# A change to a kernel

A Trainium2 kernel in raw Bass. Each change is traced through the code before it is run; then its result is given, and at the end why.

## The inputs

From the reference program:

~~~python
D_MODEL = 1024
BATCH = 1
SEQ = 1024
DEPTH = 2
CHUNK = 64
N_META = 16
N_A_LAYERS = DEPTH // 2
N_B_LAYERS = DEPTH - N_A_LAYERS
GDN_HEADS = 8
GDN_HEAD_DIM = 128
GDN_WIDTH = GDN_HEADS * GDN_HEAD_DIM
CONV_WIDTH = 4
SB_HEADS = 16
SB_HEAD_DIM = 64
SB_WIDTH = SB_HEADS * SB_HEAD_DIM
SB_BLOCK = 128
D_FF = -(-(8 * D_MODEL) // (3 * 256)) * 256
GDN_IN_COLS = 4 * GDN_WIDTH + 2 * GDN_HEADS
EPS = 1e-6
kernel_name = "yoco_gdn_stickbreaking_hybrid"
_drawn_inputs = setup_inputs
def setup_inputs(seed: int = 0) -> dict:
    key = jax.random.key(seed)
    ks = jax.random.split(key, 20)
    f32 = jnp.float32
    dense = lambda k, shape, fan_in: jax.random.normal(k, shape, f32) * (fan_in ** -0.5)
    gain = lambda k, shape: 1.0 + 0.02 * jax.random.normal(k, shape, f32)
    dt = jnp.exp(jax.random.uniform(ks[5], (N_A_LAYERS, GDN_HEADS), f32, math.log(1e-3), math.log(1e-1)))
    return {
        "x": jax.random.normal(ks[0], (BATCH, SEQ, D_MODEL), f32),
        "meta_tokens": jax.random.normal(ks[1], (N_META, D_MODEL), f32),
        "gdn_norm_g": gain(ks[2], (N_A_LAYERS, D_MODEL)),
        "gdn_w_in": dense(ks[3], (N_A_LAYERS, D_MODEL, GDN_IN_COLS), D_MODEL),
        "gdn_conv_w": dense(ks[4], (N_A_LAYERS, CONV_WIDTH, 3 * GDN_WIDTH), CONV_WIDTH),
        "gdn_a_log": jnp.log(jax.random.uniform(ks[6], (N_A_LAYERS, GDN_HEADS), f32, 1.0, 16.0)),
        "gdn_dt_bias": dt + jnp.log(-jnp.expm1(-dt)),
        "gdn_onorm_g": gain(ks[7], (N_A_LAYERS, GDN_HEAD_DIM)),
        "gdn_w_out": dense(ks[8], (N_A_LAYERS, GDN_WIDTH, D_MODEL), GDN_WIDTH),
        "kv_norm_g": gain(ks[9], (D_MODEL,)),
        "w_kv": dense(ks[10], (D_MODEL, 2 * SB_WIDTH), D_MODEL),
        "sb_norm_g": gain(ks[11], (N_B_LAYERS, D_MODEL)),
        "sb_w_q": dense(ks[12], (N_B_LAYERS, D_MODEL, SB_WIDTH), D_MODEL),
        "sb_w_o": dense(ks[13], (N_B_LAYERS, SB_WIDTH, D_MODEL), SB_WIDTH),
        "ffn_norm_g": gain(ks[14], (DEPTH, D_MODEL)),
        "ffn_w_gate_up": dense(ks[15], (DEPTH, D_MODEL, 2 * D_FF), D_MODEL),
        "ffn_w_down": dense(ks[16], (DEPTH, D_FF, D_MODEL), D_FF),
        "final_norm_g": gain(ks[17], (D_MODEL,)),
    }
def setup_inputs(seed=0):
    import zlib
    import numpy as np
    out = dict(_drawn_inputs(seed))
    spreads = {}
    factors = {'gdn_onorm_g': 4.438,
     'kv_norm_g': 5.395,
     'sb_norm_g': 8.0,
     'ffn_norm_g': 3.021,
     'final_norm_g': 2.872}
    for name, (base, spread) in spreads.items():
        noise = np.random.default_rng([zlib.crc32(name.encode()), seed]).standard_normal(out[name].shape)
        drawn = base * np.exp(spread * noise) if base else spread * noise
        out[name] = __import__('jax').numpy.asarray(drawn.astype(out[name].dtype))
    for name, factor in factors.items():
        out[name] = (out[name] * factor).astype(out[name].dtype)
    return out
~~~

## The kernel

This version passes the check below. Parts that the changes do not touch are left out, as marked.

~~~python
import concourse.bass as bass
from concourse import mybir
from contextlib import ExitStack
F32 = mybir.dt.float32
F32R = mybir.dt.float32r
BF16 = mybir.dt.bfloat16
ALU = mybir.AluOpType
ACT = mybir.ActivationFunctionType
D = 1024
KT = D // 128
SEQ = 1024
META = 16
L = SEQ + META
# ... lines 14 to 16 left out
C = 104
NC = L // C
HG = 4
GW = HG * C
# ... lines 21 to 25 left out
LOG_EXP = "natural_log_exp_and_others"
QB = SEQ // 128
PAIRS = 8
ALL_CH = [(0, 348), (348, 346), (694, 346)]
# ... lines 30 to 37 left out
        self.mm0 = prev.mm0 + prev.mm if prev else 0
# ... lines 39 to 42 left out
P_IN = Phase(32, 4, ALL_CH, None)
P_GO = Phase(8, 4, ALL_CH, P_IN)
P_KV = Phase(16, 4, ALL_CH, P_GO)
P_Q = Phase(8, 4, SEQ_CH, P_KV)
P_O = Phase(8, 4, SEQ_CH, P_Q)
TAKEN0 = {P_IN: 6, P_GO: 102, P_KV: 126, P_Q: 174, P_O: 190}
SMALL = 15
# ... lines 50 to 83 left out
GP = 2 * FG
DOWN_K = [(0, 4), (4, 4), (8, 3)]
NP = GP + 4 * len(DOWN_K)
# ... lines 87 to 142 left out
def trunk(nc, x, meta_tokens, gdn_norm_g, gdn_w_in, gdn_conv_w, gdn_a_log, gdn_dt_bias, gdn_onorm_g,
# ... lines 144 to 164 left out
    with ctx:
# ... lines 166 to 175 left out
        class Mill:
# ... lines 177 to 183 left out
            def weight_block(self, p, i):
                kn, raw = tiles_of(p), self.RAW[p % 2]
# ... lines 186 to 289 left out
        with ExitStack() as a:
            def over_x(name, shape, dt=F32):
                return a.enter_context(nc.sbuf_tensor(name, shape, dt))
            with ExitStack() as b:
                xin = b.enter_context(nc.sbuf_tensor("xin", [128, 9, D], F32))
                prow = b.enter_context(nc.sbuf_tensor("prow", [128, 128], F32))
                prow2 = b.enter_context(nc.sbuf_tensor("prow2", [24, 128], F32))
                sqx = b.enter_context(nc.sbuf_tensor("sqx", [128, D], F32))
# ... lines 298 to 307 stand in the diff
                gts = b.enter_context(nc.sbuf_tensor("gts", [C, NC, 8], F32))
                gT = b.enter_context(nc.sbuf_tensor("gT", [8 * NC, C], F32))
            with ExitStack() as b:
                raw45 = [b.enter_context(nc.sbuf_tensor(f"raw{s}", [128, D], F32)) for s in (4, 5)]
            WL45 = [over_x(f"WL{s}", [128, D], F32R) for s in (4, 5)]
            WH45 = [over_x(f"WH{s}", [128, D], F32R) for s in (4, 5)]
# ... lines 314 to 317 left out
            with ExitStack() as b:
                b.enter_context(nc.sbuf_tensor("sqb_pad", [128, 64], F32))
                sqb = b.enter_context(nc.sbuf_tensor("sqb", [128, 2, KT, 348], F32))
        with ExitStack() as a:
# ... lines 322 to 346 left out
        with ExitStack() as a:
# ... lines 348 to 350 left out
        with ExitStack() as a:
            def gdn_const(name, shape, dt=F32):
                return a.enter_context(nc.sbuf_tensor(name, shape, dt))
            tri = gdn_const("tri", [C, C])
            negm = gdn_const("negm", [C, C])
            lvl = gdn_const("lvl", [C, LEVELS, C])
            ab = gdn_const("ab", [C, NC, 16])
            sm = gdn_const("sm", [C, NC, 40])
            wab = gdn_const("wab", [128, KT, 32])
# ... lines 360 to 365 stand in the diff
            def key_query(tag):
                return ([att(f"KL{tag}{i}", [128, L], F32R) for i in range(2)],
# ... lines 368 to 386 left out
        with ExitStack() as a:
            def core(name, shape, dt=F32):
# ... lines 389 to 404 stand in the diff
            U[1] = pair("U1", [C, GW])
            attn[1] = pair("attn1", [C, GW])
            Qd[1] = pair("Qd1", [128, GW])
            Kd[1] = pair("Kd1", [C, 512])
            M = pair("M", [C, GW])
            TX = pair("TX", [128, TXW])
            X5 = pair("X5", [C, 256])
            MB = pair("MB", [C, 256])
            Ru = pair("Ru", [C, 512])
            S = pair("S", [128, 512])
# ... lines 415 to 428 stand in the diff
        raw_in = [sem(f"raw_in{s}") for s in range(4)]
        raw_in += [None, None] + raw_in
        w_gain, w_hi, w_lo, mm_chunk, taken = (sem(n) for n in ("w_gain", "w_hi", "w_lo", "mm_chunk", "taken"))
# ... lines 432 to 438 left out
        ab_in, ab_h, ab_l, ab_mm, ab_cp, sml = (sem(n) for n in (
            "ab_in", "ab_h", "ab_l", "ab_mm", "ab_cp", "sml"))
        conv = sem("conv")
        ob = sem("ob")
        stored = [sem("stored0"), sem("stored1")]
# ... lines 444 to 450 left out
        cs = {}
# ... lines 452 to 455 left out
        c_load, c_loadv, c_gb, c_gs, c_gate, c_s0, x_hi, x_lo, x_lp = (sem(n) for n in (
# ... lines 457 to 496 left out
        (t_vload, t_hi, t_lo, t_zero, t_z, t_kp, t_km, t_p, t_tr, t_ca, t_pv, t_ot, t_oh, t_ol) = (
            sem(f"t_{n}") for n in "vload hi lo zero z kp km p tr ca pv ot oh ol".split())
# ... lines 499 to 516 left out
        def weights_of(ph, j):
            w = {P_GO: w_go, P_KV: w_kvv, P_Q: w_q, P_O: w_o}[ph]
            return w[:, :, ds(j * 128, 128)]
        def slot3(t):
            return t[:, :].rearrange("p (k n) -> p k n", k=KT)
# ... lines 522 to 527 stand in the diff
        PLACE = {P_GO: {lc: i for i, lc in enumerate(GO_ORDER)},
                 P_O: {(l, ch): 2 * l + ch for l in range(8) for ch in range(2)}}
        X_GROUP = [0, 0, 1, 1, 2, 2, 2, 3, 3]
# ... lines 531 to 534 left out
        def _(sp):
            def in_weight(j):
                h, s = IN_JOBS[j]
                sp.dma_start(slot3(raw[j % 4]), w_in[:, :, h * 128 + s * D:h * 128 + s * D + 128]).then_inc(raw_in[j % 4], 16)
# ... lines 539 to 549 left out
            sp.dma_start(wab[:, :, 0:16], w_in[:, :, 4 * D:4 * D + 16]).then_inc(ab_in, 16)
            sp.dma_start(alog[:, :], gdn_a_log[0:1, :].broadcast_to([C, 8])).then_inc(c_dt, 16)
            sp.dma_start(dtb[:, :], gdn_dt_bias[0:1, :].broadcast_to([C, 8])).then_inc(c_dt, 16)
            for j in range(4, 4 * GH):
                sp.wait_ge(mm_chunk, OPENED[j - 4, 2] if j < 6 else 3 * (j - 3))
                in_weight(j)
                if j == 12:
                    sp.wait_ge(sml, SMALL)
                    sp.dma_start(s_g.rearrange("c h j -> (c h) j"), gT[:, :]).then_inc(c_gs, 16)
                if j == 30:
                    sp.wait_ge(c_gs, 16)
                    sp.dma_start(gBc[:, :, :], s_g[0:1].broadcast_to([128, 8, C])).then_inc(c_gb, 16)
                    for b in range(2):
# ... lines 563 to 573 stand in the diff
            for c in range(1, NC):
                for g in range(2):
                    sp.wait_ge(cs["eg"][g], c)
# ... lines 577 to 586 left out
                    gate_load(c - 2)
            gate_load(NC - 2)
            for g in range(2):
                sp.wait_ge(cs["up"][g], NC - 1)
                sp.wait_ge(cs["r"][g], NC - 1)
                sp.wait_ge(cs["att"][g], NC)
                sp.wait_ge(cs["ks"][g], NC - 1)
                sp.wait_ge(cs["lt"][g], 6 * (NC - 1))
            def weight(ph, l):
                s = 6 + l % 4 if ph in (P_KV, P_Q) else l % 4
                sp.dma_start(slot3(raw[s]), weights_of(ph, l)).then_inc(raw_in[s], 16)
            def plain(ph, first):
                for l in range(first, ph.jobs):
                    sp.wait_ge(mm_chunk, ph.mm0 + ph.nch * (l - 3))
# ... lines 601 to 631 left out
            def loads(m):
                for p in range(NP):
                    if p % 2 == 0 and 2 <= p <= GP:
                        keep_rest(m, p // 2 - 1)
                    chunk = (p + 1 - GP) // 4 if p + 1 >= GP and (p + 1 - GP) % 4 == 0 and p + 1 < NP else None
# ... lines 637 to 649 left out
            for l in range(4, P_GO.jobs):
                sp.wait_ge(mm_chunk, P_GO.mm0 + max(PLACE[P_GO][l - 4, ch] for ch in range(3)) + 1)
# ... lines 652 to 664 left out
            for l in range(4):
                sp.wait_ge(mm_chunk, P_Q.mm0 - 3 * (3 - l))
                weight(P_Q, l)
            def load_pair(j):
                KL, KH, QS = keys_of(j)
                for b in range(2):
                    head = slice(64 * b, 64 * b + 64)
                    for half in range(2):
                        rows = slice(64 * half, 64 * half + 64)
                        sp.dma_start(KL[b][rows, :].bitcast(F32), s_kl[j, head]).then_inc(t_load[b], 16)
                        sp.dma_start(QS[b][rows, :].bitcast(F32), (s_qh, s_ql)[half][j, head]).then_inc(t_load[b], 16)
                        sp.dma_start(KH[b][rows, :].bitcast(F32), s_kh[j, head]).then_inc(t_load[b], 16)
            def load_v(j):
                sp.dma_start(dvT_of(j)[:, :], s_dv[j]).then_inc(t_vload, 16)
            for l in range(4, P_Q.jobs):
                sp.wait_ge(mm_chunk, P_Q.mm0 + P_Q.nch * (l - 3))
                weight(P_Q, l)
                if l == 5:
                    sp.wait_ge(stored[0], stored_by(16))
                    load_pair(0)
                    load_v(0)
            sp.wait_ge(mm_chunk, P_O.mm0)
            for j in range(1, PAIRS):
                sp.wait_ge(stored[j % 2], stored_by(16 + j))
# ... lines 689 to 699 left out
            sp.wait_ge(mm_chunk, P_O.mm0 + 1)
# ... lines 701 to 705 left out
            sp.dma_start(gB1[:, :], final_norm_g.rearrange("(a n) -> a n", a=1).broadcast_to([128, D])).then_inc(c_dt, 16)
# ... lines 707 to 711 left out
            for b in range(2):
                sp.wait_ge(stored[b], stored_by(22 + b))
        @block.gpsimd
        def _(pool):
# ... lines 716 to 756 left out
            def squares(h, g):
                pool.wait_ge(c_load, 16 * (h + 1))
                if h:
                    pool.wait_ge(cs["ss"][g], h)
# ... lines 761 to 776 stand in the diff
                    if c == 0:
                        pool.wait_ge(lt0, g + 1)
# ... lines 779 to 781 left out
                if v < 5:
# ... lines 783 to 785 left out
                    pool.tensor_tensor(split(lt, v), lower(n3, v),
                                       lower(lvl[:, k, :], v).unsqueeze(1).broadcast_to([C, HG, count, width]),
                                       ALU.mult).then_inc(cs["lt"][g], 1)
                else:
                    pool.tensor_tensor(by_head(LT[g][:, 1280:1440]), n3[:, :, 64:C],
                                       lvl[:, k, 64:C].unsqueeze(1).broadcast_to([C, HG, C - 64]), ALU.mult).then_inc(cs["lt"][g], 1)
            def first_mask(h, g):
# ... lines 793 to 795 left out
                pool.tensor_tensor(by_head(U[h % 2][g][:, :]), by_head(NT[h % 2][g][:, :]),
                                   lvl[:, 0, :].unsqueeze(1).broadcast_to([C, HG, C]), ALU.mult).then_inc(cs["m0"][g], 1)
            def decayed(h, g, w):
                dst = (Kde, Qd)[w][h % 2][g]
                pool.wait_ge(cs["kn"][g], h + 1)
                pool.wait_ge(cs["eg"][g], h + 1)
                if h > 1:
                    pool.wait_ge(cs[("ks", "op")[w]][g], h - 1)
                pool.tensor_tensor(by_head(dst[:, :]), KQ[g][:, :, w, :], by_head(EG[g][:, :]), ALU.mult).then_inc(cs["qk"][g], 1)
            def fade(t, g):
# ... lines 806 to 809 left out
                else:
                    pool.wait_ge(c_s0, 6)
                pool.tensor_tensor(by_head(S[g][:, :]), by_head(S[g][:, :]),
                                   egl[:, t % 3, HG * g:HG * g + HG].unsqueeze(2).broadcast_to([128, HG, 128]),
                                   ALU.mult).then_inc(cs["sm2"][g], 1)
            for c in range(-1, NC + 1):
                levels, t, h = 0 <= c < NC, c - 1, c + 1
                tail, head = 0 <= t, h < NC
                if levels:
                    mask(c, 4, 0)
                    decayed(c, 1, 0)
                    mask(c, 1, 1)
                if head and h:
                    squares(h, 0)
                if levels:
                    mask(c, 2, 1)
# ... lines 826 to 831 stand in the diff
                    mask(c, 4, 1)
                if tail and t < NC - 1:
# ... lines 834 to 840 stand in the diff
                    mask(c, 6, 0)
                if head:
                    first_mask(h, 0)
                if levels:
                    mask(c, 6, 1)
# ... lines 846 to 851 stand in the diff
                if c == -1:
                    for g in range(2):
                        pool.memset(S[g][:, :], 0.0).then_inc(c_s0, 1)
                        pool.memset(X5[g][0:64, :], 0.0).then_inc(c_s0, 1)
            t0, n = ALL_CH[1]
# ... lines 857 to 860 left out
            def mill(m):
# ... lines 862 to 880 left out
                def gate_scaled(p, n):
                    g, b = p // 2, BLOCKS[n]
                    pool.wait_ge(*since(m.f_g, 4 * g + n + 1))
                    pool.tensor_tensor(m.out_block(p, b), m.out_block(p, b), m.factor(b[1]), ALU.mult).then_inc(m.f_r[0], 1)
                def activated(p, n):
# ... lines 886 to 888 left out
                    pool.tensor_tensor(m.out_block(p, b), m.out_block(p, b), m.out_block(p - 1, b), ALU.mult).then_inc(m.f_a[0], 1)
# ... lines 890 to 898 left out
                for l in range(8):
# ... lines 900 to 903 left out
                    if l < 4:
                        pool.wait_ge(taken, m.ready(l))
# ... lines 906 to 924 left out
            def store(l):
                m, b, n = l % 8, l % 2, L if l < 16 else SEQ
                pool.wait_ge(t_lo, l + 1)
                if l // 8 != 1:
                    pool.dma_start((s_kh, None, s_qh)[l // 8][m], partH[b][:, 0:n].bitcast(F32)).then_inc(stored[b], 16)
                    pool.dma_start((s_kl, None, s_ql)[l // 8][m], partL[b][:, 0:n].bitcast(F32)).then_inc(stored[b], 16)
                else:
                    pool.dma_start(s_dv[m], partL[b][:, :].bitcast(F32)).then_inc(stored[b], 16)
            def unseen(unit):
                n = z_place(unit)[1]
                last = P_of(unit)[:, n - 128:n]
                pool.wait_ge(t_kp, unit + 1)
# ... lines 937 to 946 left out
            pool.wait_ge(mm_chunk, P_O.mm0)
# ... lines 948 to 960 left out
        def _(act):
            def hi(s, count):
                act.wait_ge(raw_in[s], count)
                act.activation(WH[s][:, :], raw[s][:, :], ACT.Copy).then_inc(w_hi, 1)
            def hi_scaled(s, count):
                act.wait_ge(w_gain, count)
                act.activation(WH[s][:, :], raw[s][:, :], ACT.Copy).then_inc(w_hi, 1)
            def rsqrt(dst, sums, i):
                act.wait_ge(ss_r, i + 1)
                act.activation(dst, sums, ACT.Ln, bias=epsc[:, 0:1], scale=1.0 / D).then_inc(ssln, 1)
# ... lines 971 to 996 left out
            act.activation(rcol[:, 0:9], rcol[:, 0:9], ACT.Ln, bias=epsc[:, 0:1], scale=1.0 / D).then_inc(x_rc, 1)
            act.wait_ge(x_rc, 1)
            act.activation(rcol[:, 0:9], rcol[:, 0:9], ACT.Exp, scale=-0.5).then_inc(x_rc, 1)
            hi_scaled(2, 3)
            act.wait_ge(x_rb, 4)
            act.activation(rsA[:, META:META + 512], PS[:, 6, :], ACT.Copy).then_inc(x_r, 1)
            act.wait_ge(x_rb, 8)
            act.activation(rsA[:, META + 512:L], PS[:, 7, :], ACT.Copy).then_inc(x_r, 1)
            act.wait_ge(x_rb, 9)
            act.activation(rsA[:, 0:META], PS[:, 6, 0:META], ACT.Copy).then_inc(x_r, 1)
            hi_scaled(3, 4)
            def in_job(j):
                b = j % 2
                if j < QKV:
                    act.wait_ge(conv, 4 * (j + 1))
                else:
                    act.wait_ge(taken, TAKEN0[P_IN] + 3 * (j + 1))
                if j > 1:
# ... lines 1015 to 1021 stand in the diff
                    act.wait_ge(cs["kn"][1 - g], h + g)
                b0 = 4 if g and h else 6
                act.activation(rr[:, :, :], PS[:, b0:b0 + 2, 0:GW], ACT.Ln, bias=epsc[:, 0:1]).then_inc(cs["rn"][g], 1)
                act.wait_ge(cs["rn"][g], 2 * h + 1)
                act.activation(rr[:, :, :], rr[:, :, :], ACT.Exp, scale=-0.5).then_inc(cs["rn"][g], 1)
            for j in range(4):
                in_job(j)
            act.preload_act_table_set(LOG_EXP)
            act.wait_ge(c_dt, 32)
            act.wait_ge(sml, 2)
            act.activation(t80[1][:, :, :], t80[1][:, :, :], ACT.Exp, scale=-1.0).then_inc(sml, 1)
            act.activation(t80[2][:, :, :], ab[:, :, 8:16], ACT.Exp, scale=-1.0).then_inc(sml, 1)
            act.activation(alog[:, :], alog[:, :], ACT.Exp).then_inc(sml, 1)
            act.wait_ge(sml, 5)
            act.activation(t80[1][:, :, :], t80[1][:, :, :], ACT.Ln, bias=epsc[0:C, 1:2]).then_inc(sml, 1)
            in_job(4)
            in_job(5)
# ... lines 1039 to 1054 stand in the diff
                act.wait_ge(c_gb, 16 * (h + 1))
                if h:
                    act.wait_ge(cs["qk"][g], 2 * h)
# ... lines 1058 to 1060 left out
                act.activation(egl[:, h % 3, HG * g:HG * g + HG].unsqueeze(2), gBc[:, HG * g:HG * g + HG, C - 1:C],
                               ACT.Exp).then_inc(cs["eg"][g], 1)
            def masked(h, g):
                act.wait_ge(cs["dm"][g], h + 1)
                act.activation(kdx[g][:, :], kdx[g][:, :], ACT.Exp).then_inc(cs["dec"][g], 1)
                if h:
                    act.activation(dec[g][:, :], dec[g][:, :], ACT.Exp).then_inc(cs["dec"][g], 1)
# ... lines 1068 to 1072 left out
            def copy_x(c, v, g):
# ... lines 1074 to 1076 left out
                else:
                    if c == 0:
                        act.wait_ge(c_s0, 6)
# ... lines 1080 to 1083 left out
                    act.activation(U[c % 2][g][:, :], PS[0:C, 2 * g + 1, 0:GW], ACT.Copy).then_inc(cs["xc"][g], 1)
# ... lines 1085 to 1089 left out
            def result(t, g):
# ... lines 1091 to 1094 left out
                act.activation(osq[g][:, :], PS[:, 4 + g, 0:GW], ACT.Square).then_inc(cs["oc"][g], 1)
                act.activation(o[g][:, :], PS[:, 4 + g, 0:GW], ACT.Copy).then_inc(cs["oc"][g], 1)
            def result_norm(t, g):
# ... lines 1098 to 1100 left out
                act.activation(ro[g][:, :], PS[:, 4 + g, 0:GW], ACT.Ln, bias=epsc[:, 0:1], scale=1.0 / GD).then_inc(cs["orn"][g], 1)
                act.wait_ge(cs["orn"][g], 2 * t + 1)
                act.activation(ro[g][:, :], ro[g][:, :], ACT.Exp, scale=-0.5).then_inc(cs["orn"][g], 1)
            def high(ch, g):
                t0, n = ALL_CH[ch]
# ... lines 1106 to 1111 left out
            for c in range(-1, NC + 1):
                levels, t, h = 0 <= c < NC, c - 1, c + 1
                tail, head = 0 <= t, h < NC
                if c == NC:
                    hi(2, 16 * (P_GO.slot0[2] + 1))
# ... lines 1117 to 1122 stand in the diff
                    later_half(c, 1, 0)
                    copy_x(c, 1, 1)
                    later_half(c, 2, 1)
                if head:
                    decays(h, 0)
                if head and h:
# ... lines 1129 to 1389 left out
        def _(dve):
            def lo(s, count):
                dve.wait_ge(w_hi, count)
                dve.tensor_tensor(WL[s][:, :], raw[s][:, :], WH[s][:, :].bitcast(F32), ALU.subtract).then_inc(w_lo, 1)
            def gain(s, col, count):
                dve.wait_ge(raw_in[s], count)
                dve.tensor_tensor(slot3(raw[s]), slot3(raw[s]), pvec[:, col:col + KT].unsqueeze(2).broadcast_to([128, KT, 128]),
                                  ALU.mult).then_inc(w_gain, 1)
# ... lines 1398 to 1428 left out
            dve.tensor_tensor(wab[:, :, 0:16], wab[:, :, 0:16], pvec[:, GN:GN + KT].unsqueeze(2).broadcast_to([128, KT, 16]),
                              ALU.mult).then_inc(ab_h, 1)
# ... lines 1431 to 1433 left out
            for i in (1, 2, 3, 4, 5, 6, 7, 8, 0):
# ... lines 1435 to 1440 left out
                dve.tensor_scalar(rdiag[:, b, :], ident[:, :], rcol[:, i:i + 1], None, ALU.mult).then_inc(x_dg, 1)
            dve.memset(cin[:, 0:3], 0.0).then_inc(p_cp, 1)
            lo(2, 3)
            def decay_rows(ch):
                t0, n = ALL_CH[ch]
                dve.wait_ge(ab_mm, ch + 1)
                dve.tensor_tensor(abT[:, t0:t0 + n], PS[:, 6 + ch % 2, 0:n], rsA[:, t0:t0 + n], ALU.mult).then_inc(ab_cp, 1)
            def in_job(j):
                h, s = IN_JOBS[j]
                dst, o = (cin, 3) if s < 3 else (cac, 0)
                if s == 3:
                    dve.wait_ge(ob, j)
                elif j:
                    dve.wait_ge(conv, 4 * j)
                else:
                    dve.wait_ge(x_r, 3)
                for ch, (t0, n) in enumerate(ALL_CH):
                    dve.wait_ge(mm_chunk, OPENED[j, ch] if j < 2 else 3 * j + ch + 1)
                    dve.tensor_tensor(dst[:, o + t0:o + t0 + n], PS[:, 3 * (j % 2) + ch, 0:n], rsA[:, t0:t0 + n],
                                      ALU.mult).then_inc(taken, 1)
                if s < 3:
                    dve.wait_ge(taken, TAKEN0[P_IN] + 3 * j + 3)
                    if j:
                        dve.wait_ge(ob, j)
                    dve.wait_ge(p_cp, 6)
                    for i in range(4):
                        w = pvec[:, CONV + 24 * i + 8 * s + h:CONV + 24 * i + 8 * s + h + 1]
                        if i == 0:
                            y = dve.tensor_scalar(cac[:, :], cin[:, 0:L], w, None, ALU.mult)
                        else:
                            dve.wait_ge(conv, 4 * j + i)
# ... lines 1472 to 1478 stand in the diff
                dve.wait_ge(c_gb, 16 * (h + 1))
                if h:
                    dve.wait_ge(cs["att"][g], h)
                    dve.wait_ge(cs["kd"][g], h)
                for i in range(HG):
                    y = dve.scalar_tensor_tensor(dec[g][:, i * C:(i + 1) * C], gBc[0:C, HG * g + i, :],
                                                 sm[:, h, HG * g + i:HG * g + i + 1], negm[:, :], ALU.subtract, ALU.add)
                if h == 0:
                    y.then_inc(dm0, 1)
            def unit(h, g):
                dve.wait_ge(cs["rn"][g], 2 * h + 2)
                dve.wait_ge(c_load, 16 * (h + 1))
                if h:
                    dve.wait_ge(cs["tr"][g], h)
                    dve.wait_ge(cs["qk"][g], 2 * h)
                dve.tensor_tensor(KQ[g][:, :, 0, :], Xqk[:, 8 + HG * g:8 + HG * g + HG, :], by_head(rr[:, 1, :]), ALU.mult)
                dve.scalar_tensor_tensor(KQ[g][:, :, 1, :], Xqk[:, HG * g:HG * g + HG, :], GD ** -0.5, by_head(rr[:, 0, :]),
                                         ALU.mult, ALU.mult).then_inc(cs["kn"][g], 1)
            dve.sem_inc(taken, TAKEN0[P_IN])
# ... lines 1498 to 1509 left out
            dve.tensor_tensor(t80[0][:, :, :], a3, dtb[:, :].unsqueeze(1).broadcast_to([C, NC, 8]), ALU.add).then_inc(sml, 1)
            dve.wait_ge(sml, 1)
            dve.scalar_tensor_tensor(t80[1][:, :, :], t80[0][:, :, :], -1.0, t80[0][:, :, :], ALU.mult, ALU.max).then_inc(sml, 1)
            in_job(4)
            dve.wait_ge(sml, 6)
            dve.tensor_scalar(t80[0][:, :, :], t80[0][:, :, :], 0.0, None, ALU.max).then_inc(sml, 1)
            dve.wait_ge(sml, 7)
            dve.tensor_tensor(t80[0][:, :, :], t80[0][:, :, :], t80[1][:, :, :], ALU.add).then_inc(sml, 1)
            dve.tensor_scalar(t80[2][:, :, :], t80[2][:, :, :], 1.0, None, ALU.add).then_inc(sml, 1)
            dve.wait_ge(sml, 9)
            dve.scalar_tensor_tensor(gts[:, :, :], t80[0][:, :, :], -1.0, alog[:, :].unsqueeze(1).broadcast_to([C, NC, 8]),
                                     ALU.mult, ALU.mult).then_inc(sml, 1)
# ... lines 1522 to 1538 stand in the diff
                if h:
                    first_differences(h, g)
                dve.tensor_tensor(kdx[g][:, :].unsqueeze(2), gBc[0:C, HG * g:HG * g + HG, C - 1:C],
                                  sm[:, h, HG * g:HG * g + HG].unsqueeze(2), ALU.subtract).then_inc(cs["dm"][g], 1)
            def scores(h, g):
                b0, p = (4 if g else 6), h % 2
                dve.wait_ge(cs["kk"][g], h + 1)
                dve.wait_ge(cs["dec"][g], 2 * h + 2 if h else 1)
# ... lines 1547 to 1550 left out
                for i in range(HG):
                    y = dve.scalar_tensor_tensor(NT[p][g][:, i * C:(i + 1) * C], PS[0:C, b0 + i // 2, 2 * C * (i % 2):2 * C * (i % 2) + C],
                                                 sm[:, h, 8 + HG * g + i:9 + HG * g + i], dec[g][:, i * C:(i + 1) * C],
                                                 ALU.mult, ALU.mult)
                y.then_inc(cs["nt"][g], 1)
                dve.tensor_tensor(attn[p][g][:, :].rearrange("p (b h j) -> p b h j", b=2, h=2),
                                  PS[0:C, b0:b0 + 2, 0:GW].rearrange("p b (h w j) -> p b h w j", h=2, w=2)[:, :, :, 1, :],
                                  dec[g][:, :].rearrange("p (b h j) -> p b h j", b=2, h=2), ALU.mult).then_inc(cs["att"][g], 1)
            def keys(h, g):
                dve.wait_ge(cs["tr"][g], h + 1)
                dve.wait_ge(cs["dec"][g], 2 * h + 1 if h else 2)
                if h > 1:
                    dve.wait_ge(cs["sp"][g], h - 1)
                dve.tensor_tensor(by_head(Kd[h % 2][g][:, :]), by_head(PS[0:C, 6, :]),
                                  kdx[g][:, :].unsqueeze(2).broadcast_to([C, HG, 128]), ALU.mult).then_inc(cs["kd"][g], 1)
            def first_m(h, g):
                dve.wait_ge(cs["ft"][g], h + 1)
                if h == 0:
                    dve.wait_ge(c_s0, 2)
# ... lines 1570 to 1595 left out
            def updates(t, g):
                dve.wait_ge(cs["up"][g], t + 1)
                dve.tensor_tensor(by_head(Ru[g][:, :]), by_head(PS[0:C, 4 + g, :]),
                                  sm[:, t, 16 + HG * g:16 + HG * g + HG].unsqueeze(2).broadcast_to([C, HG, 128]),
                                  ALU.mult).then_inc(cs["us"][g], 1)
# ... lines 1601 to 1604 left out
            def gated(t, g):
                dve.wait_ge(cs["orn"][g], 2 * t + 2)
                dve.wait_ge(cs["oc"][g], 2 * t + 2)
                dve.tensor_tensor(o[g][:, :], o[g][:, :], ro[g][:, :], ALU.mult).then_inc(cs["on"][g], 1)
                dve.wait_ge(cs["on"][g], 2 * t + 1)
                dve.wait_ge(c_gate, 16 * (t + 1))
                dve.scalar_tensor_tensor(onx[:, HG * g:HG * g + HG, t * C:(t + 1) * C], by_head(o[g][:, :]), pvec[:, ON:ON + 1],
                                         Gt[:, HG * g:HG * g + HG, :], ALU.mult, ALU.mult).then_inc(cs["on"][g], 1)
            def go_add(l, ch):
                t0, n = ALL_CH[ch]
                i = PLACE[P_GO][l, ch]
                dve.wait_ge(mm_chunk, P_GO.mm0 + i + 1)
                dve.tensor_tensor(hT[:, l, t0:t0 + n], PS[:, GO_BANK[i], 0:n], hT[:, l, t0:t0 + n], ALU.add).then_inc(taken, 1)
# ... lines 1618 to 1622 left out
            for c in range(-1, NC + 1):
                levels, t, h = 0 <= c < NC, c - 1, c + 1
                tail, head = 0 <= t, h < NC
# ... lines 1626 to 1636 left out
                if c == NC:
                    lo(2, P_GO.job0 + 3)
                    lo(3, P_GO.job0 + 4)
# ... lines 1640 to 1643 left out
                if head:
                    differences(h, 1)
                if head and h:
                    unit(h, 0)
                if levels:
                    add_u(c, 2, 1)
                    add_u(c, 1, 0)
                if tail and t < NC - 1:
                    state(t, 1)
# ... lines 1653 to 1658 stand in the diff
                    add_u(c, 3, 1)
                if c == NC - 1:
                    low(0, 0)
                    low(0, 1)
                if head and h:
                    unit(h, 1)
                if head:
                    scores(h, 0)
                if levels:
                    add_u(c, 3, 0)
                if c == NC - 1:
# ... lines 1670 to 1675 stand in the diff
                if c == NC - 1:
# ... lines 1677 to 1682 stand in the diff
                    gated(t, 1)
                if head:
                    first_m(h, 0)
# ... lines 1686 to 1688 left out
                if head:
# ... lines 1690 to 1696 left out
            def mill(m):
# ... lines 1698 to 1704 left out
                def gained_low(q, k, t, h, high, count):
                    dve.wait_ge(*since(high, count))
                    dve.scalar_tensor_tensor(m.q_low(q, k, 1)[:, 0, :], m.half_stream(t, h), m.gain_of(t),
                                             m.q_high(q, k, 1)[:, 0, :].bitcast(F32), ALU.mult, ALU.subtract).then_inc(m.q_lo[0], 1)
                def gained_less(q, k, t, h, less):
                    dve.scalar_tensor_tensor(m.q_full(q, k, 1)[:, 0, :], m.half_stream(t, h), m.gain_of(t),
                                             m.q_full(less, k, 1)[:, 0, :], ALU.mult, ALU.subtract).then_inc(m.q_t[0], 1)
# ... lines 1712 to 1729 left out
                def scaled(p, n):
# ... lines 1731 to 1734 left out
                    dve.tensor_tensor(m.out_block(p, b), m.out_block(p, b), m.factor(b[1]), ALU.mult).then_inc(m.f_s[0], 1)
# ... lines 1736 to 1751 left out
                def residual(l, ch):
                    t0, n = ph.chunks[ch]
                    place = PLACE[ph][l, ch]
                    dve.wait_ge(mm_chunk, ph.mm0 + place + 1)
                    bank = 2 * (l % 2) + ch if m.layer else GO_BANK[place]
                    dst = hT[:, l, t0:t0 + n]
                    dve.tensor_tensor(dst, PS[:, bank, 0:n], dst, ALU.add).then_inc(taken, 1)
# ... lines 1759 to 1915 left out
        def _(pe):
            def chunk(s, bank, t0, n, hi=YH, low=YL, late=None):
                for k in range(KT):
                    if late and k == KT - 1:
                        pe.wait_ge(*late)
                    wh, wl = WH[s][:, 128 * k:128 * k + 128], WL[s][:, 128 * k:128 * k + 128]
                    xh, xl = hi[:, k, t0:t0 + n], low[:, k, t0:t0 + n]
                    pe.matmul(PS[:, bank, 0:n], wl, xh, start=(k == 0), stop=False)
                    pe.matmul(PS[:, bank, 0:n], wh, xl, start=False, stop=False)
                    m = pe.matmul(PS[:, bank, 0:n], wh, xh, start=False, stop=(k == KT - 1))
                m.then_inc(mm_chunk, 1)
# ... lines 1927 to 1939 left out
            def first_chunk(j, ch):
                t0, n = ALL_CH[ch]
                pe.wait_ge(w_lo, j + 1)
# ... lines 1943 to 1990 left out
            def in_job(j):
                pe.wait_ge(w_lo, j + 1)
                for ch, (t0, n) in enumerate(ALL_CH):
                    pe.wait_ge(taken, TAKEN0[P_IN] + 3 * j + ch - 5)
                    chunk(j % 4, 3 * (j % 2) + ch, t0, n)
            def key_sums(h, g):
# ... lines 1997 to 2008 left out
                pe.matmul(PS[:, b0, 0:GW], ones[:, :], sq[g][:, 0, :], start=True, stop=True)
                pe.matmul(PS[:, b0 + 1, 0:GW], ones[:, :], sq[g][:, 1, :], start=True, stop=True).then_inc(cs["ss"][g], 1)
            decay_products(0)
            decay_products(1)
            in_job(2)
            decay_products(2)
            in_job(3)
            pe.wait_ge(ab_cp, 3)
            pe.wait_ge(p_cp, 6)
            for c in range(NC):
                m = pe.matmul(PS[0:C, 6, 16 * c:16 * c + 16], abT[:, c * C:(c + 1) * C], pick[:, :], start=True, stop=True)
            m.then_inc(ab_mm, 1)
            in_job(4)
            in_job(5)
            pe.wait_ge(cst2, CONSTS)
# ... lines 2024 to 2033 stand in the diff
                b0 = 4 if g else 6
                pe.wait_ge(cs["kn"][g], h + 1)
# ... lines 2036 to 2042 stand in the diff
                if h > 1 and g == 1:
                    pe.wait_ge(cs["orn"][0], 2 * h - 3)
                    pe.wait_ge(cs["orn"][1], 2 * h - 3)
# ... lines 2046 to 2060 left out
                    m = pe.transpose(PS[0:C, 7, i * 128:(i + 1) * 128], Xv[:, HG * g + i, :], ident[:, :])
                m.then_inc(cs["tr"][g], 1)
            def first_t(h, g):
# ... lines 2064 to 2069 stand in the diff
            def level_x(c, v, g):
                if v < 5:
# ... lines 2072 to 2080 left out
                    if v < 4:
                        for q in range(2):
                            pe.transpose(PS[:, 2 * g, q * C:(q + 1) * C], MB[g][:, 128 * q:128 * q + 128], ident[0:C, 0:C])
# ... lines 2084 to 2118 left out
            def from_state(t, g):
# ... lines 2120 to 2122 left out
                else:
                    pe.wait_ge(c_s0, 6)
# ... lines 2125 to 2156 left out
            def output_sums(t, g):
# ... lines 2158 to 2160 left out
                pe.matmul(PS[:, 4 + g, 0:GW], ones[:, :], osq[g][:, :], start=True, stop=True).then_inc(cs["oss"][g], 1)
            def go_chunk(l, ch):
                t0, n = ALL_CH[ch]
                i = PLACE[P_GO][l, ch]
                pe.wait_ge(w_lo, P_GO.job0 + l + 1)
# ... lines 2166 to 2176 left out
                if GO_PREV[i] >= 0:
                    pe.wait_ge(taken, TAKEN0[P_GO] + GO_PREV[i] + 1)
                chunk(l % 4, GO_BANK[i], t0, n, XH, XL)
            for c in range(-1, NC + 1):
                levels, t, h = 0 <= c < NC, c - 1, c + 1
                tail, head = 0 <= t, h < NC
# ... lines 2183 to 2227 left out
                if head:
# ... lines 2229 to 2239 left out
                if levels:
                    level_x(c, 4, 1)
# ... lines 2242 to 2247 stand in the diff
                if c == NC - 1:
# ... lines 2249 to 2254 stand in the diff
                    level_x(c, 5, 0)
                    level_x(c, 5, 1)
                if c == NC - 1:
                    go_chunk(*GO_ORDER[1])
                if head:
# ... lines 2260 to 2264 left out
            def mill(m):
# ... lines 2266 to 2291 left out
                def acc_free(n):
                    taken0 = TAKEN0[ph]
                    if m.layer:
                        return [drained(n - 8)] if n >= 8 else {2: [(taken, taken0 + 16)], 6: [(ssln, R0[ph] + 2)]}.get(n, [])
# ... lines 2296 to 2330 left out
            def turn_values(j, g):
# ... lines 2332 to 2336 left out
                else:
                    pe.wait_ge(taken, TAKEN0[P_Q] + 2 * (P_Q.jobs - 2))
# ... lines 2339 to 2484 left out
~~~

## The check

Each version is built for the chip and then run in the instruction-level simulator with its race detector on. The run must end, and the outputs must be finite and agree with the reference within bounds. A version can fail by a data race, a semaphore race, a deadlock, NaN or inf, wrong values, a read of memory that it has not written, or a refusal by the build. The simulator fills memory that was never written with NaN and refuses most reads of bytes that still belong to an earlier tile. The race detector takes semaphore waits and drains, with what follows from them, as order. Queue order serves between TensorE's matmuls and transposes, except in the row-tile case below; on another engine it does not order a compute instruction's write after an earlier compute instruction's read, whatever the distance. It also counts as data races, when nothing orders them, two engines on one PSUM bank and 32-partition quadrant, reads included; two matmuls from different row tiles of one tiling mode into one bank and quadrant; and two Pool instructions in which different Q7 cores both read or both write the same 16 partitions, the cores being counted from each operand's start partition. A wait on an engine's compute instruction covers its earlier compute instructions. Most reads of SBUF or PSUM bytes last written under another tensor's name are refused, padding included.

## Change 1, to the kernel above

~~~diff
--- before.py
+++ after.py
@@ -298,10 +298,16 @@
             with ExitStack() as b:
                 b.enter_context(nc.sbuf_tensor("xpad", [128, KT, L], F32))
                 obuf = b.enter_context(nc.sbuf_tensor("obuf", [128, 2, L], F32))
-                cin = b.enter_context(nc.sbuf_tensor("cin", [128, L + 3], F32))
+                with ExitStack() as e:
+                    cin = e.enter_context(nc.sbuf_tensor("cin", [128, L + 3], F32))
+                lastH = b.enter_context(nc.sbuf_tensor("lastH", [128, D], F32R))
+                b.enter_context(nc.sbuf_tensor("cin_pad", [128, L + 3 - D], F32))
                 cac = b.enter_context(nc.sbuf_tensor("cac", [128, L], F32))
                 rsA = b.enter_context(nc.sbuf_tensor("rsA", [128, L], F32))
-                abT = b.enter_context(nc.sbuf_tensor("abT", [128, L], F32))
+                with ExitStack() as e:
+                    abT = e.enter_context(nc.sbuf_tensor("abT", [128, L], F32))
+                lastL = b.enter_context(nc.sbuf_tensor("lastL", [128, D], F32R))
+                b.enter_context(nc.sbuf_tensor("abT_pad", [128, L - D], F32))
                 alog = b.enter_context(nc.sbuf_tensor("alog", [C, 8], F32))
                 dtb = b.enter_context(nc.sbuf_tensor("dtb", [C, 8], F32))
                 t80 = [b.enter_context(nc.sbuf_tensor(f"t80_{i}", [C, NC, 8], F32)) for i in range(3)]
@@ -360,6 +366,9 @@
             rcol = gdn_const("rcol", [128, 16])
             rdiag = gdn_const("rdiag", [128, 2, 128])
             pick = gdn_const("pick", [128, 16])
+            dec_1 = gdn_const("dec_1", [C, GW])
+            kdx = [gdn_const(f"kdx_{g}", [C, HG]) for g in range(2)]
+            egl = gdn_const("egl", [128, 3, 8])
         with ExitStack() as a:
             def att(name, shape, dt=F32):
                 return a.enter_context(nc.sbuf_tensor(name, shape, dt))
@@ -389,16 +398,16 @@
                 return a.enter_context(nc.sbuf_tensor(name, shape, dt))
             def pair(name, shape):
                 return [core(f"{name}_{g}", shape) for g in range(2)]
-            dec = pair("dec", [C, GW])
+            dec = [core("dec_0", [C, GW]), dec_1]
             NT, Kde, V, U, attn, Qd, Kd = ([None, None] for _ in range(7))
             NT[0] = pair("NT0", [C, GW])
-            Kde[0] = pair("Kde0", [128, GW])
             V[0] = pair("V0", [C, 512])
             U[0] = pair("U0", [C, GW])
             attn[0] = pair("attn0", [C, GW])
-            Qd[0] = pair("Qd0", [128, GW])
             Kd[0] = pair("Kd0", [C, 512])
             LT = pair("LT", [C, 5 * 256 + 160])
+            Kde[0] = pair("Kde0", [128, GW])
+            Qd[0] = pair("Qd0", [128, GW])
             NT[1] = pair("NT1", [C, GW])
             Kde[1] = pair("Kde1", [128, GW])
             V[1] = pair("V1", [C, 512])
@@ -415,14 +424,13 @@
             o = pair("o", [128, GW])
             osq = pair("osq", [128, GW])
             ro = pair("ro", [128, GW])
-            kdx = pair("kdx", [C, HG])
-            egl = core("egl", [128, 3, 8])
             Gt = core("Gt", [128, 8, C])
         with ExitStack() as a:
             raw = [a.enter_context(nc.sbuf_tensor(f"raw{s}", [128, D], F32)) for s in range(4)] + raw45
         WL = [keep(f"WL{s}", [128, D], F32R) for s in range(4)] + WL45
         WH = [keep(f"WH{s}", [128, D], F32R) for s in range(4)] + WH45
         raw, WL, WH = raw + kraw, WL + kWL, WH + kWH
+        raw, WL, WH = raw + raw[3:4], WL + [lastL], WH + [lastH]
         YH = keep("YH", [128, KT, L], F32R)
         YL = keep("YL", [128, KT, L], F32R)
         PS = ctx.enter_context(nc.psum_tensor("PS", [128, 8, 512], F32))
@@ -522,6 +530,9 @@
         TILES = [(0, META, 8)] + [(META + 128 * t, 128, t) for t in range(8)]
         IN_JOBS = [(h, s) for h in range(GH) for s in range(3)] + [(h, 3) for h in range(GH)]
         QKV = 3 * GH
+        LAST = len(IN_JOBS) - 1
+        LAST_BANK = [3, 1, 3]
+        LAST_SLOT = 10
         GO_ORDER = [(0, 0), (1, 0), (0, 1), (1, 1), (2, 0), (2, 1), (3, 0), (3, 1), (0, 2), (1, 2), (2, 2), (3, 2)] + [(l, ch) for l in range(4, 8) for ch in range(3)]
         GO_BANK = [6, 7, 2, 3, 0, 1, 6, 7, 4, 5] + [i % 6 for i in range(8, 10)] + [i % 6 for i in range(12, 24)]
         GO_PREV = [max([v for v in range(i) if GO_BANK[v] == GO_BANK[i]], default=-1) for i in range(24)]
@@ -563,11 +574,11 @@
                         sp.wait_ge(stored[b], 8 * QKV)
                     sp.dma_start(Xqk[:, :, :], s_in[0, :, 0:16 * C].rearrange("p (t j) -> p t j", j=C)).then_inc(c_load, 16)
                     sp.dma_start(Xv[:, :, :], s_in[0, :, 16 * C:24 * C].rearrange("p (t j) -> p t j", j=C)).then_inc(c_loadv, 16)
-            for b in range(2):
-                sp.wait_ge(stored[b], 16 * 16)
-            sp.wait_ge(mm_chunk, P_GO.mm0)
             def gate_load(t):
-                if t:
+                if t == 0:
+                    for b in range(2):
+                        sp.wait_ge(stored[b], 16 * 16)
+                else:
                     for g in range(2):
                         sp.wait_ge(cs["on"][g], 2 * t)
                 sp.dma_start(Gt[:, :, :], s_in[t, :, 24 * C:32 * C].rearrange("p (t j) -> p t j", j=C)).then_inc(c_gate, 16)
@@ -761,16 +772,16 @@
                 src = Xqk[:, :, :].rearrange("p (w h) j -> p w h j", w=2)[:, :, HG * g:HG * g + HG, :]
                 pool.tensor_tensor(sq[g][:, :, :].rearrange("p w (h j) -> p w h j", h=HG), src, src,
                                    ALU.mult).then_inc(cs["sq"][g], 1)
-            for j, (h, s) in enumerate(IN_JOBS):
+            def keep_in(j):
+                h, s = IN_JOBS[j]
                 pool.wait_ge(ob, j + 1)
                 pool.dma_start(s_in_w[h + s * 8:h + s * 8 + 1].rearrange("t p c j -> p (t c) j"),
                                obuf[:, j % 2, :].rearrange("p (c j) -> p c j", j=C)).then_inc(stored[j % 2], 16)
+            for j in range(LAST):
+                keep_in(j)
                 if j == 27:
                     squares(0, 0)
                     squares(0, 1)
-            pool.wait_ge(mm_chunk, P_GO.mm0)
-            for g in range(2):
-                pool.memset(MB[g][:, :], 0.0).then_inc(c_s0, 1)
             def mask(c, k, g):
                 if k == 1:
                     pool.wait_ge(cs["nt"][g], c + 1)
@@ -826,6 +837,8 @@
                     mask(c, 3, 1)
                     decayed(c, 1, 1)
                     mask(c, 5, 0)
+                if c == 0:
+                    keep_in(LAST)
                 if tail and t < NC - 1:
                     fade(t, 0)
                 if levels:
@@ -834,7 +847,7 @@
                     fade(t, 1)
                 if head and h:
                     squares(h, 1)
-                if head:
+                if head and h:
                     decayed(h, 0, 0)
                 if levels:
                     mask(c, 5, 1)
@@ -846,6 +859,12 @@
                 if head:
                     mask(h, 1, 0)
                     first_mask(h, 1)
+                if c == -1:
+                    pool.wait_ge(mm_chunk, P_GO.mm0)
+                    for g in range(2):
+                        pool.memset(MB[g][:, :], 0.0).then_inc(c_s0, 1)
+                    decayed(0, 0, 0)
+                if head:
                     decayed(h, 0, 1)
                     mask(h, 2, 0)
                     mask(h, 3, 0)
@@ -1015,7 +1034,7 @@
                     act.wait_ge(stored[b], 16 * (j // 2))
                 act.activation(obuf[:, b, :], cac[:, :], ACT.Silu).then_inc(ob, 1)
                 if j + 4 < len(IN_JOBS):
-                    hi_scaled(j % 4, j + 5)
+                    hi_scaled(j % 4 if j + 4 < LAST else LAST_SLOT, j + 5)
             def norms(h, g):
                 act.wait_ge(cs["ss"][g], h + 1)
                 if g or h:
@@ -1039,16 +1058,15 @@
             act.wait_ge(sml, 13)
             act.activation(sm[:, :, 0:8], PS[0:C, 7, 0:8 * NC].rearrange("p (c h) -> p c h", h=8), ACT.Copy).then_inc(sml, 1)
             act.activation(gT[:, :], PS[0:8 * NC, 6, 0:C], ACT.Copy).then_inc(sml, 1)
-            for j in range(6, len(IN_JOBS)):
+            for j in range(6, LAST):
                 in_job(j)
                 if j in (28, 30):
                     act.preload_act_table_set(LOG_EXP)
                     norms(0, j // 2 - 14)
-            act.preload_act_table_set(LOG_EXP)
             for g in range(2):
                 act.wait_ge(dm0, g + 1)
                 act.activation(dec[g][:, :], dec[g][:, :], ACT.Exp).then_inc(cs["dec"][g], 1)
-            act.wait_ge(mm_chunk, P_GO.mm0)
+            act.wait_ge(mm_chunk, 3 * LAST)
             for g in range(2):
                 act.activation(LT[g][:, :], epsc[0:C, 2:3].broadcast_to([C, 1440]), ACT.Copy).then_inc(lt0, 1)
             def decays(h, g):
@@ -1117,6 +1135,9 @@
                     hi(3, 16 * (P_GO.slot0[3] + 1))
                 if levels:
                     values(c, 1)
+                    if c == 0:
+                        in_job(LAST)
+                        act.preload_act_table_set(LOG_EXP)
                     copy_x(c, 0, 1)
                     later_half(c, 1, 1)
                     copy_x(c, 0, 0)
@@ -1472,7 +1493,7 @@
                             y = dve.scalar_tensor_tensor(cac[:, :], cin[:, i:i + L], w, cac[:, :], ALU.mult, ALU.add)
                         y.then_inc(conv, 1)
                 if j + 3 < len(IN_JOBS):
-                    lo((j + 3) % 4, j + 4)
+                    lo((j + 3) % 4 if j + 3 < LAST else LAST_SLOT, j + 4)
                 if j + 4 < len(IN_JOBS):
                     gain(j % 4, GN, 16 * (j // 4 + 2))
             def first_differences(h, g):
@@ -1522,17 +1543,21 @@
             dve.reciprocal(sm[:, :, 16:24], t80[2][:, :, :]).then_inc(sml, 1)
             dve.wait_ge(sml, 11)
             dve.tensor_scalar(sm[:, :, 8:16], sm[:, :, 16:24], -1.0, None, ALU.mult).then_inc(sml, 1)
-            for j in range(5, len(IN_JOBS)):
+            def last_taken(ch):
+                t0, n = ALL_CH[ch]
+                if ch == 0:
+                    dve.wait_ge(ob, LAST)
+                dve.wait_ge(mm_chunk, 3 * LAST + ch + 1)
+                dve.tensor_tensor(cac[:, t0:t0 + n], PS[:, LAST_BANK[ch], 0:n], rsA[:, t0:t0 + n], ALU.mult).then_inc(taken, 1)
+            for j in range(5, LAST):
                 in_job(j)
-                if j in (28, 30):
-                    unit(0, j // 2 - 14)
-                if j == 30:
-                    dve.wait_ge(sml, SMALL)
-                    dve.wait_ge(mm_chunk, 3 * 29)
-                    for g in (0, 1):
-                        first_differences(0, g)
+                if j == 28:
+                    unit(0, 0)
             dve.wait_ge(sml, SMALL)
-            dve.wait_ge(mm_chunk, P_GO.mm0)
+            dve.wait_ge(mm_chunk, 3 * 29)
+            for g in (0, 1):
+                first_differences(0, g)
+            unit(0, 1)
             for g in range(2):
                 dve.memset(PS[:, 2 * g, :], 0.0)
             def differences(h, g):
@@ -1653,6 +1678,8 @@
                     state(t, 0)
                 if head:
                     differences(h, 0)
+                if c == -1:
+                    last_taken(0)
                 if levels:
                     add_u(c, 2, 0)
                 if levels:
@@ -1670,6 +1697,8 @@
                     lo(0, P_GO.job0 + 1)
                 if head:
                     scores(h, 1)
+                if c == -1:
+                    last_taken(1)
                 if levels:
                     add_u(c, 4, 1)
                     add_u(c, 4, 0)
@@ -1677,6 +1706,8 @@
                     lo(1, P_GO.job0 + 2)
                 if head:
                     keys(h, 0)
+                if c == -1:
+                    last_taken(2)
                 if levels:
                     residue(c, 0)
                 if tail:
@@ -2024,10 +2055,16 @@
             pe.wait_ge(sml, 12)
             pe.matmul(PS[0:C, 7, 0:8 * NC], tri[:, :], gts[:, :, :].rearrange("p c h -> p (c h)"), start=True, stop=True)
             pe.matmul(PS[0:8 * NC, 6, 0:C], gts[:, :, :].rearrange("p c h -> p (c h)"), tri[:, :], start=True, stop=True).then_inc(sml, 1)
-            for j in range(6, len(IN_JOBS)):
+            def last_chunk(ch):
+                t0, n = ALL_CH[ch]
+                pe.wait_ge(w_lo, LAST + 1)
+                pe.wait_ge(taken, TAKEN0[P_IN] + (3 * LAST - 5, 3 * LAST - 1, 3 * LAST + 1)[ch])
+                chunk(LAST_SLOT, LAST_BANK[ch], t0, n)
+            for j in range(6, LAST):
                 in_job(j)
                 if j in (28, 30):
                     key_sums(0, j // 2 - 14)
+            last_chunk(0)
             def hd(t, h, w=C):
                 return t[:, h * w:(h + 1) * w]
             def key_products(h, g):
@@ -2036,7 +2073,7 @@
                 if h == 0 and g == 0:
                     pe.wait_ge(cs["rn"][1], 1)
                 if h == 0 and g == 1:
-                    pe.wait_ge(taken, TAKEN0[P_GO])
+                    pe.wait_ge(taken, TAKEN0[P_IN] + 3 * LAST - 3)
                 if h > 1 and g == 0:
                     pe.wait_ge(cs["snew"][0], h - 1)
                     pe.wait_ge(cs["snew"][1], h - 1)
@@ -2064,6 +2101,8 @@
                 pe.wait_ge(cs["m0"][g], h + 1)
                 if h:
                     pe.wait_ge(cs["xc"][g], 6 * h)
+                else:
+                    pe.wait_ge(taken, TAKEN0[P_GO])
                 for i in range(HG):
                     m = pe.transpose(PS[0:C, 2 * g + 1, i * C:(i + 1) * C], hd(U[h % 2][g], i), ident[0:C, 0:C])
                 m.then_inc(cs["ft"][g], 1)
@@ -2242,6 +2281,8 @@
                     level_u(c, 3, 0)
                 if head:
                     key_products(h, 1)
+                if c == -1:
+                    last_chunk(1)
                 if levels:
                     level_x(c, 4, 0)
                     level_u(c, 4, 1)
@@ -2249,6 +2290,8 @@
                     go_chunk(*GO_ORDER[0])
                 if head:
                     turned(h, 0)
+                if c == -1:
+                    last_chunk(2)
                 if levels:
                     level_u(c, 4, 0)
                     from_state(c, 0)
~~~

### Trace

1. Hunks in order.
- 298: `lastH` takes the bytes of `cin` and `lastL` those of `abT`, each with a pad.
- 360, 389, 415: `dec_1`, `kdx`, `egl` move to `gdn_const`; `Kde0`, `Qd0` go behind `LT`; `raw/WL/WH[10]` appear, with raw[10] = raw[3].
- 522: `LAST` = 31, banks 3, 1, 3, slot 10.
- 563: SP waits for `stored` 256 move into `gate_load(0)`; its mm_chunk wait goes.
- 761 to 846: Pool `keep_in(31)` moves to c = 0; the `MB` memsets and `decayed(0,0,*)` move behind mm_chunk 96 at c = -1.
- 1015 to 1117: ACT uses slot 10, runs job 31 at c = 0, and waits for mm_chunk 93 before `LT`.
- 1472 to 1677: DVE uses slot 10, reads the last chunks by `last_taken`, and moves `unit(0,1)` and `first_differences`.
- 2024 to 2249: PE gets `last_chunk` and new `taken` waits.

2. Overlay sizes. `cin` is (L+3)*4 = 4172 B; `lastH` 4096 + pad 76 = 4172. `abT` is 4160; `lastL` 4096 + 64 = 4160. `cac`, `rsA` and `alog` keep their places. If each size is rounded up to 32 B, both sides come to 4192 and 4160 again.

3. Is `cin` still used when `lastH` is written? `cin` serves s < 3, jobs 0 to 23. ACT `in_job(27)` writes `lastH` by `hi_scaled(10, 32)`. ACT has waited `conv` 96 in job 23, which covers every convolution read. `abT` was read by PE before `ab_mm`'s last increment, and job 4 onward follows it. DVE writes `lastL` in `in_job(28)` after w_hi 32. All 1024 columns of each are written under the new names before PE reads them. Closed.

4. Job 31's raw tile. raw[3] is gained at j = 27 with `16 * (27//4 + 2)` = 128, the eighth load. `hi_scaled` waits w_gain 32, `lo` waits w_hi 32, PE waits w_lo 32. The list index is 4 + 2 + 4 = 10, and P_KV/P_Q use 6 to 9, so 10 is the new entry.

5. Core layout. The `with` block for `raw` closes before the `WL` keeps, so raw lies on WL0..3, and the core tensors appear to begin at the same base. WL is bytes 0 to 16384, WH to 32768, YH to 66048, YL to 99328. New core: dec_0 1664; NT0 to 4992; V0 to 9088; U0 to 12416; attn0 to 15744; Kd0 to 19840; LT (11520) to 31360. Kde0 starts at 31360 and crosses into YH at 32768. Everything up to LT stays off YH/YL, which `last_chunk` still reads.

6. Are low core bytes overwritten while live? `first_differences` waits mm_chunk 87, so job 28 in slot 0 is finished. `LT` on WH waits mm_chunk 93, so jobs to 30 are finished, and job 31 reads slot 10. attn0 (12416 to 15744) lies on raw[3]: DVE writes it in `scores` after `kk`; PE issues `key_products` after `last_chunk(0)`, which waited w_lo 32, and that follows both reads of raw[3]. Closed.

7. High core bytes before mm_chunk 96? Kde0 and Qd0: `decayed(0,0,*)` now follow Pool's wait for 96. MB, S and X5 memsets follow it too. M: `first_m` waits c_s0 >= 2, which only the MB memsets give, and DVE has already passed 96. NT1 and attn1 come at c = 0, after DVE's `last_taken(2)`. ACT's `copy_x(0,..)` follows `in_job(31)`, which waits taken 102. Gt waits stored 256, hence job 31. kdx and egl, written at c = -1 by `differences` and `decays`, would have lain in YL and are moved. Does `EG`, written by `decays(0,g)` before 96, hit a live buffer? Its declaration is left out. Xqk 6656 + Xv 3328 + gBc 3328 + sq 6656 + KQ 6656 + rr 3328 + EG 3328 = 33280, exactly `xpad` (8*1040*4), if the att set is those tensors; that keeps EG off obuf.

8. PSUM counts. Base is 6. Bank 3 was last job 29 ch 0: taken 6+88 = 94, and 6+93-5 = 94. Bank 1 was job 30 ch 1: 6+92 = 98, the same as the code. The second use of bank 3 follows `last_taken(0)`: 6+94 = 100, the same. `key_products(0,1)` uses banks 4 and 5, last read by job 29: taken 96 = 6+93-3. `first_t` uses banks 1 and 3 and waits 102, all last reads. Scores on 4 to 7 touch neither bank 1 nor 3.

9. `dve.memset(PS[:, 2g, :])` on banks 0 and 2 follows DVE's own reads for job 30. Is that write ordered? `unit(0,1)` waits rn[1] >= 2; ACT's `norms(0,1)` comes after its `in_job(30)`, which waited taken 99. That covers all reads of banks 0 to 2, so moving `unit` there closes it.

10. `cac` reuse: `last_taken(0)` waits ob >= 31, so the silu of job 30 has read it. ACT's job 31 waits taken 102, then stored[1] >= 240 (jobs 1..29 odd, 15 stores). obuf[:,1] is free. `keep_in(31)` waits ob 32.

11. Deadlock at c = -1. DVE: differences, last_taken(0), scores(0,0), scores(0,1), last_taken(1), keys(0,0), last_taken(2). PE: last_chunk(0), key_products, last_chunk(1), turned(0,0), last_chunk(2), then later work. Each DVE wait on PE is met by an earlier PE item: 94, kk[0], kk[1], 95, tr[0], 96. last_chunk(2) needs taken 100, given before scores. Pool's wait for 96 sits after `mask(0,1,0)`, and the printed PE path to 96 has no Pool wait. The position of `first_t` is left out; it must follow last_chunk(2), and DVE's `first_m` comes after `last_taken(2)`, which fits.

12. Deadlock at c = 0. Pool's `squares(1,0)` waits c_load 32 ahead of `keep_in(31)`. Does SP hold that load behind stored 256? The old waits stood before the c loop; now only `gate_load(0)` has them. Its call is `gate_load(c - 2)`, nested deeper and so presumably first reached at c = 2, after the c = 1 load. The removed mm_chunk wait guarded Gt, now covered through stored. No cycle.

13. ACT tables. `norms(0,1)` loads LOG_EXP at j = 30 and no Silu follows before the dec exps, so the dropped preload is harmless. Job 31's Silu at c = 0 is followed by a new preload. The Trainium skill's ScalarE page says that the compiler back end puts a load before an activation needing one, which covers the Silu itself.

14. Space. gdn_const grows by 1664 + 64 + 96 = 1824 B if each size is rounded up to 32 B; its surroundings are left out, so the total cannot be formed. Core shrinks by the same amount. `onx` may lie over obuf, but `gated(0)` waits c_gate, hence the job 31 store.

15. Forecast. No fault was found. The riskiest new access is PE's reading of YH/YL at c = -1 beside core writes, closed by `pool.wait_ge(mm_chunk, P_GO.mm0)` and by DVE's own wait in `last_taken(2)`. What remains open is unseen layout (gdn_const neighbours, EG) and hidden waits. The version should pass.

Verdict before the run: it passes the check (chance of passing: 77 in 100).

### Result

The version failed with a data race.

~~~text
RaceCondition: Single-core race (core 0)
READ(attn0_0) without proper synchronization with prior op WRITE(raw3) that updates raw_in3 to 144, but this READ only waited on raw_in3 >= 128. The prior op is SDMA packets on HWDGE queue of SP (qSPDynamicHW) engines 0,1,2,3,4,5,6,7,8,9,10,11,12,13,14,15 (#83 on engine 0).
Prior Instruction I-286 :  SP DMACopy out=[dt.float32@raw3_set:[[1024, 128], [128, 8], [1, 128]]] in=[dt.float32@in_gdn_w_out_set+384:[[1024, 128], [131072, 8], [1, 128]]] queue=qSPDynamicHW mode=Copy oob_is_err=True cce_op=AluOpType.bypass single_packet=False ant_dge_precooked=True  update:S[raw_in3]+=16
Current Instruction I-19954 :  PE Matmult out=[dt.float32@PS_set+2048:[[4096, 128], [1, 104]]] in=[dt.float32@attn0_0_set:[[416, 104], [1, 104]], dt.float32@Ru_0_set:[[512, 104], [1, 128]]] start_tensor_calc=False stop_tensor_calc=True tile_size=(128, 128) tile_position=(0, 0) 
~~~

## Trying a fix

SP's DMA of output-projection weight 3 lifts raw_in3 to 144 and overwrites raw3, bytes 12288 to 16384. PE's product of attn0_0 and Ru_0 reads those bytes with raw_in3 known only to 128. Before the change attn0 began at 17408, above raw3. Moving dec_1, Kde0 and Qd0 put attn0 at 12416 to 15744 and Kd0 at 15744, while SP's waits (`up`, `r`, `att`, `ks`, `lt`) cover neither's last read. The same shift put LT_0 at 19840 to 25600, on WH0 and WH1. `lo(0, ...)` and `lo(1, ...)` need those tiles at c = NC - 1, while LT is live. A wait before raw3 would miss this second overlap. The repair restores the old core offsets, with a pad for dec_1. LT_0 then reaches 33920, past YH's start at 32768, so its clearing needs mm_chunk 96.

~~~diff
--- before.py
+++ after.py
@@ -400,13 +400,14 @@
                 return [core(f"{name}_{g}", shape) for g in range(2)]
             dec = [core("dec_0", [C, GW]), dec_1]
+            core("dec_pad", [C, GW])
             NT, Kde, V, U, attn, Qd, Kd = ([None, None] for _ in range(7))
             NT[0] = pair("NT0", [C, GW])
+            Kde[0] = pair("Kde0", [128, GW])
             V[0] = pair("V0", [C, 512])
             U[0] = pair("U0", [C, GW])
             attn[0] = pair("attn0", [C, GW])
+            Qd[0] = pair("Qd0", [128, GW])
             Kd[0] = pair("Kd0", [C, 512])
             LT = pair("LT", [C, 5 * 256 + 160])
-            Kde[0] = pair("Kde0", [128, GW])
-            Qd[0] = pair("Qd0", [128, GW])
             NT[1] = pair("NT1", [C, GW])
             Kde[1] = pair("Kde1", [128, GW])
@@ -1067,5 +1068,5 @@
                 act.wait_ge(dm0, g + 1)
                 act.activation(dec[g][:, :], dec[g][:, :], ACT.Exp).then_inc(cs["dec"][g], 1)
-            act.wait_ge(mm_chunk, 3 * LAST)
+            act.wait_ge(mm_chunk, P_GO.mm0)
             for g in range(2):
                 act.activation(LT[g][:, :], epsc[0:C, 2:3].broadcast_to([C, 1440]), ACT.Copy).then_inc(lt0, 1)
~~~

Core offsets up to `ro` return to the passing kernel's, so raw3 ends below attn0 and WH0 and WH1 end below LT. The early core writes end at 28160, below YH; LT is cleared only after 96. PE's printed path to 96 needs the first `dec` increments, which ACT gives before that wait, so no cycle shows. Core stays 160 B smaller than before the change. Left-out waits in `turned` and the neighbours of the three moved constants remain the risk. Chance of passing: 80 in 100.

The patched version passed the check.

The pass confirms that the old offsets with `dec_pad` cure the race, though the patched version was not run on a chip. They take back the core reorder and ACT's earlier clearing of `LT`; the rest of the change stays. The second overlap, of `LT_0` with WH0 and WH1, was not shown to be a fault: slice 5 of `LT_0` starts at 24960, above WH1's end at 24576, `lo(1, ...)` stands after `add_u(c, 4, 0)`, and how `hi(0)` and `hi(1)` are ordered is left out. SP's waits before `weight` were another place.

## Why change 1 failed

The rule comes from the message and the code: a load over a live tensor that another engine reads needs a wait that covers its last reader. `att` counts DVE's writes, and `up` at 9 comes even before `updates(8, g)` writes `Ru`. Before the change only the layout protected these lines.

A chip could be harmed: SP and PE are ordered only by semaphores, and weights could replace `attn0` before chunk 8's output.

The trace in hindsight. Step 6 went wrong. It placed "attn0 (12416 to 15744)" on raw[3] and wrote "Closed" after ordering only the beginning: job 31's weights are read before `scores` writes `attn0`. It tested no later write of raw3, though `weight` goes to `raw[s]` with `s = l % 4`, so slot 3 is loaded again while chunk 8 may be unfinished.

SP's waits stand in printed lines, with no `op` and no `sp`. The printed `decayed` waits `op` before reusing `Qd`, and `keys` waits `sp` before reusing `Kd`, so `sp` marks the reader of `Kd`. Whether `op` also covers the matmul that reads `attn` rests on left-out lines. No step tested `Kd0_0`, which also reaches into raw3. The message reports only `attn0_0`; that the last read of `Kd0_0` was uncovered too, as the try says, rests on left-out lines. Step 5 listed the new offsets against WH, YH and YL, but no step compared them with the later loads.

Step 15 named the YH/YL reads as the riskiest access; the message points elsewhere. The layout sums of step 5 and the semaphore counts of steps 8 and 10 hold on recount.

To carry over. When a reorder of overlaid tensors puts new ones over a DMA staging buffer, check both ends of the overlap. The waits or explicit drains before the next load into that buffer must cover, directly or through what follows from them, the last compute access to each tensor now on its bytes, reads included.
